# Two-layer trunk: differential attention with gMLP, then gated recurrence, each with SwiGLU

A Trainium2 kernel in Tile, and a series of changes to it. Each change is traced through the code, then its result is given.

The kernel runs two layers over a 256-by-2048 activation held in four `h` tiles: an even layer with differential attention and a gated MLP, an odd layer with a gated recurrence evaluated level by level, and a feed-forward block after each. Weights arrive by DMA into `raw` tiles; the scalar engine copies them to `whi` and the vector engine forms the remainder `wlo`, so that three matmuls per block approximate a float32 product in PSUM. Attention, the spatial gate and the scans are Python generators; `tick()` interleaves them with the weight streams, except the second half of the spatial gate, which a plain loop runs to its end. Tiles come from pools whose tags own a fixed number of slots, and the framework tracks reads and writes of each tile and inserts every wait. `final_block` applies the last residual, the normalisation and the gain, and stores the output from `fo`.

## The inputs

The reference program's inputs, by name, type and shape:

~~~text
x: float32 [1, 256, 2048]
mix_norm: float32 [2, 2048]
even_w_in: float32 [1, 2048, 5120]
even_w_out: float32 [1, 2048, 2048]
diff_lq1: float32 [1, 64]
diff_lk1: float32 [1, 64]
diff_lq2: float32 [1, 64]
diff_lk2: float32 [1, 64]
diff_subln: float32 [1, 128]
gmlp_ln_g: float32 [1, 1024]
gmlp_ln_b: float32 [1, 1024]
gmlp_w_s: float32 [1, 8, 128, 128]
gmlp_b_s: float32 [1, 8, 128]
hgrn_w_in: float32 [1, 2048, 10240]
hgrn_w_out: float32 [1, 2048, 2048]
hgrn_lower_bounds: float32 [2, 2, 2048]
hgrn_g_norm: float32 [1, 2048]
ffn_norm: float32 [2, 2048]
ffn_w_gate: float32 [2, 2048, 5632]
ffn_w_up: float32 [2, 2048, 5632]
ffn_w_down: float32 [2, 5632, 2048]
final_norm: float32 [2048]
~~~

## The kernel

This version passes the check below.

~~~python
import math
from contextlib import ExitStack
import numpy as np
import concourse.bass as bass
import concourse.tile as tile
from concourse import mybir
from concourse.masks import make_identity
from concourse._compat import with_exitstack
F32 = mybir.dt.float32
F32R = mybir.dt.float32r
U8 = mybir.dt.uint8
BF16 = mybir.dt.bfloat16
AF = mybir.ActivationFunctionType
ALU = mybir.AluOpType
AX = mybir.AxisListType
PSUM = bass.MemoryType.PSUM
P = 128
S = 256
D = 2048
NB = 512
KG = 4
HID = 5632
HEADS_A = 8
HEADS_C = 16
EPS = 1e-6
LAM_INIT = 0.8 - 0.6 * math.exp(-0.3 * 0)
GELU_C = math.sqrt(2.0 / math.pi)
LEVELS = (1, 2, 4, 8, 16, 32, 64)
SM_MIX, SM_FFN, SM_GN, SM_LB, SM_BS, SM_SUB, SM_COS, SM_SIN = 0, 32, 64, 80, 144, 152, 153, 169
SM_N = 185
def _ap(base, offset, dims):
    return bass.AP(base.tensor, base.offset + offset, [list(base.ap[0])] + [list(d) for d in dims])
AHEAD = 400
ALIGN = 128
WLO_BUFS = 2
class Lazy:
    def __init__(self, makers=()):
        self.makers = list(makers)
        self.made = []
    def get(self, i):
        while len(self.made) <= i:
            self.made.append(self.makers[len(self.made)]())
        return self.made[i]
class Groups:
    def __init__(self, halves):
        self.halves = halves
    def get(self, i):
        return self.halves.get(2 * i + 1)
@with_exitstack
def trunk(ctx: ExitStack, tc: tile.TileContext, ins, out):
    nc = tc.nc
    const = ctx.enter_context(tc.tile_pool(name="const", bufs=1))
    small = ctx.enter_context(tc.tile_pool(name="small", bufs=4))
    align = ctx.enter_context(tc.tile_pool(name="align", bufs=1))
    align.tile([P, ALIGN // 4], F32, name="pad")
    wpool = ctx.enter_context(tc.tile_pool(name="wpool", bufs=3))
    hpool = ctx.enter_context(tc.tile_pool(name="hpool", bufs=4))
    xpool = ctx.enter_context(tc.tile_pool(name="xpool", bufs=4))
    tmp = ctx.enter_context(tc.tile_pool(name="tmp", bufs=3))
    psum = {}
    psum_scope = ExitStack()
    def banks(name, **counts):
        psum_scope.close()
        psum.clear()
        for tag, n in counts.items():
            psum[tag] = psum_scope.enter_context(
                tc.tile_pool(name=f"ps_{tag}_{name}", bufs=n, space=PSUM, reuse_waits="tile"))
    def bank(tag, shape, name):
        return psum[tag].tile(shape, F32, tag=tag, name=name)
    ctx.callback(lambda: psum_scope.close())
    banks("e", tr=2, sc=2, mm=4)
    sm = const.tile([P, SM_N], F32, name="sm")
    nc.scalar.dma_start(sm, ins["smalls"])
    ident = const.tile([P, P], F32, name="ident")
    make_identity(nc, ident)
    mhalf = const.tile([P, 4], F32, name="mhalf")
    nc.gpsimd.memset(mhalf, -0.5)
    warm = const.tile([P, 4], F32, name="warm")
    nc.scalar.activation(warm, mhalf, AF.Exp)
    marks = {}
    pieces = []
    def tick():
        while pieces:
            try:
                next(pieces[0])
                return
            except StopIteration:
                pieces.pop(0)
    def finish_pieces():
        while pieces:
            tick()
    def stream(w, nbs, kgs, xs, name, after=None, fine=False, by_block=False, ahead=True):
        pss = [[bank("mm", [P, NB], f"{name}{nb}_ps{b}") for b in range(2)] for nb in nbs]
        last = len(kgs) - 1
        held = []
        xs.get(0)
        for i, kg, nb, ps in [(i, kg, nb, ps) for i, kg in enumerate(kgs) for nb, ps in zip(nbs, pss)]:
            raw = wpool.tile([P, KG, NB], F32, tag="raw", name=f"{name}_raw{i}")
            whi = wpool.tile([P, KG, NB], F32R, tag="whi", name=f"{name}_whi{i}")
            wlo = wpool.tile([P, KG, NB], F32R, tag="wlo", name=f"{name}_wlo{i}", bufs=WLO_BUFS)
            step = 1 if fine and i == 0 else KG
            for k in range(0, KG, step):
                d = slice(k, k + step)
                nc.sync.dma_start(raw[:, d], w[nb, kg, :, d])
                with ExitStack() as order:
                    if not fine:
                        order.enter_context(tc.high_priority(offset=AHEAD))
                    elif i == 0 and k > 0:
                        order.enter_context(tc.issue_after(marks["act"]))
                        order.enter_context(tc.issue_after(marks["dve"]))
                    nc.scalar.copy(whi[:, d], raw[:, d])
                    nc.vector.tensor_tensor(wlo[:, d], raw[:, d], whi[:, d].bitcast(F32), op=ALU.subtract)
            if ahead and i < last:
                xs.get(i + 1)
            held.append((i, xs.get(i), whi, wlo))
            if by_block and i == last - 1:
                continue
            order = [(g, k, b) for g in held for k in range(KG) for b in range(2)]
            if by_block and i == last:
                order = [(g, k, b) for b in range(2) for g in held for k in range(KG)]
            held = []
            for n, ((j, (xh, xl), hi, lo), k, b) in enumerate(order):
                sl = slice(b * P, (b + 1) * P)
                first = j == 0 and k == 0
                end = j == last and k == KG - 1
                nc.tensor.matmul(ps[b], xh[:, k, sl], hi[:, k, :], start=first, stop=False)
                nc.tensor.matmul(ps[b], xh[:, k, sl], lo[:, k, :], start=False, stop=False)
                nc.tensor.matmul(ps[b], xl[:, k, sl], hi[:, k, :], start=False, stop=end)
                if n == KG - 1:
                    if after is not None:
                        after(nb, i, False)
                    tick()
            if after is not None:
                after(nb, i, True)
            tick()
        return pss
    def at_end(f):
        return lambda nb, i, end: f(i) if end else None
    def sumsq(t, ss, col, name):
        for b in range(2):
            junk = tmp.tile([P, NB], BF16, tag="junk", name=f"{name}_j{b}", bufs=2)
            nc.scalar.activation(junk, t[:, b, :], AF.Square, accum_out=ss[:, b, col:col + 1])
    def rsqrt(ms, n, name):
        r = small.tile([P, n], F32, tag="rstd", name=f"{name}_rstd")
        nc.gpsimd.tensor_tensor(r, ms, mhalf[:, :n], op=ALU.pow)
        return r
    def rsqrt_mean(total, n, width, name):
        ms = small.tile([P, width], F32, tag="ms", name=f"{name}_ms")
        nc.vector.tensor_scalar(ms, total, 1.0 / n, EPS, op0=ALU.mult, op1=ALU.add)
        return rsqrt(ms, width, name)
    def halves_T(src, pool, tag, name, gains=None):
        xt = []
        def half(h):
            if not xt:
                xt.append(pool.tile([P, 2, KG, S], F32R, tag=tag, name=f"{name}_x"))
            xh, xl = xt[0][:, 0], xt[0][:, 1]
            tp = bank("tr", [P, 2, S], f"{name}_tp{h}")
            for c in range(2):
                f0 = (h * 2 + c) * P
                for b in range(2):
                    nc.tensor.transpose(tp[:, c, b * P:(b + 1) * P], src[:, b, f0:f0 + P], ident)
            if gains is None:
                d = slice(h * 2, h * 2 + 2)
                nc.scalar.copy(xh[:, d, :], tp)
                nc.vector.tensor_tensor(xl[:, d, :], tp, xh[:, d, :].bitcast(F32), op=ALU.subtract)
            else:
                for c in range(2):
                    k = h * 2 + c
                    g = gains[k]
                    marks["act"] = nc.scalar.activation(xh[:, k, :], tp[:, c, :], AF.Copy, scale=g).ins
                    marks["dve"] = nc.vector.scalar_tensor_tensor(
                        out=xl[:, k, :], in0=tp[:, c, :], scalar=g, in1=xh[:, k, :].bitcast(F32),
                        op0=ALU.mult, op1=ALU.subtract).ins
            return xh, xl
        return [lambda: half(0), lambda: half(1)]
    def to_T(*args):
        a, b = halves_T(*args)
        a()
        return b()
    def gain_cols(base, nb):
        return [sm[:, base + nb * 4 + c:base + nb * 4 + c + 1] for c in range(4)]
    def mean_square(tiles, name):
        ss = small.tile([P, 2, 4], F32, tag="ss", name=f"{name}_ss")
        r = []
        def add(nb):
            sumsq(tiles[nb], ss, nb, f"{name}_{nb}")
            if nb == 3:
                tot = small.tile([P, 2], F32, tag="tot", name=f"{name}_tot")
                nc.vector.tensor_reduce(tot, ss, axis=AX.X, op=ALU.add)
                r.append(rsqrt_mean(tot, D, 2, name))
        return add, r
    h = []
    def norm(base, name, load=False):
        state = []
        def make(nb, half):
            if half == 0:
                if load:
                    t = hpool.tile([P, 2, NB], F32, tag="h", name=f"h{nb}")
                    for c in range(4) if nb == 0 else (slice(0, NB),):
                        f = slice(c * P, (c + 1) * P) if nb == 0 else c
                        q = nc.scalar if nb == 0 and c % 2 else nc.sync
                        q.dma_start(t[:, :, f], ins["x"][:, nb * NB + f.start:nb * NB + f.stop].rearrange("(b p) f -> p b f", p=P))
                    h.append(t)
                if nb == 0:
                    state.extend(mean_square(h, name))
                parts[nb] = halves_T(h[nb], xpool, "xT", f"{name}{nb}", gain_cols(base, nb))
            x = parts[nb][half]()
            if half == 1 and not load:
                state[0](nb)
            return x
        parts = {}
        xs = Lazy([lambda nb=nb, half=half: make(nb, half) for nb in range(4) for half in range(2)])
        def squares(nb, i, end):
            if not end:
                return
            with tc.issue_after(marks["act"]):
                state[0](i)
        return xs, lambda: state[1][0], squares
    ALLK = [0, 1, 2, 3]
    def residual(nb, pd):
        for b in range(2):
            nc.vector.tensor_tensor(h[nb][:, b, :], pd[b], h[nb][:, b, :], op=ALU.add)
    P1, P2, P3, P4, P5, P6, P7 = range(7)
    PAIRS = "NSNSNSNN"
    def gate_up(l, j, xs, combos, fx, name, plain, after):
        pattern = "N" * 8 if plain else PAIRS
        bk = [bank("mm", [P, NB], f"{name}_ps{i}") for i in range(4 if plain else 7)]
        uses = {"S": [P1, P2, P3, P6, P7, P4, P5], "N": [0, 1, 2, 3] if plain else [P2, P4, P5, P3]}
        seen, final = set(), {b: p for p in range(8) for b in uses[pattern[p]]}
        def product(b, p, x, w, end):
            (xh, xl), (hi, lo) = x, w
            nc.tensor.matmul(bk[b], xh, hi, start=b not in seen, stop=False)
            nc.tensor.matmul(bk[b], xh, lo, start=False, stop=False)
            nc.tensor.matmul(bk[b], xl, hi, start=False, stop=end and final[b] == p)
            seen.add(b)
        for p in range(8):
            raw = wpool.tile([P, 4, NB], F32, tag="raw", name=f"{name}_raw{p}")
            whi = wpool.tile([P, 4, NB], F32R, tag="whi", name=f"{name}_whi{p}")
            wlo = wpool.tile([P, 4, NB], F32R, tag="wlo", name=f"{name}_wlo{p}", bufs=WLO_BUFS)
            nc.sync.dma_start(raw, ins["w_gu"][l][j, p])
            fast = pattern[p] == "S"
            with tc.high_priority(offset=AHEAD):
                d = slice(0, 3 if fast else 4)
                nc.scalar.copy(whi[:, d], raw[:, d])
                if fast:
                    t = fx.tile([P, 4, NB], F32, tag="t", name=f"{name}_t{p}")
                    thi = fx.tile([P, 4, NB], F32R, tag="thi", name=f"{name}_thi{p}")
                    tlo = fx.tile([P, 4, NB], F32R, tag="tlo", name=f"{name}_tlo{p}")
                    nc.vector.tensor_tensor(t[:, 0:2], raw[:, 0:3:2], raw[:, 3:4].broadcast_to([P, 2, NB]), op=ALU.add)
                    nc.vector.tensor_tensor(t[:, 2], t[:, 0], raw[:, 2], op=ALU.add)
                    nc.vector.tensor_tensor(t[:, 3], t[:, 2], raw[:, 1], op=ALU.add)
                    nc.scalar.copy(thi, t)
                nc.vector.tensor_tensor(wlo[:, d], raw[:, d], whi[:, d].bitcast(F32), op=ALU.subtract)
                if fast:
                    nc.vector.tensor_tensor(tlo, t, thi.bitcast(F32), op=ALU.subtract)
            xs.get(min(p + 1, 7))
            xh, xl = xs.get(p)
            k0 = p % 2 * 2
            def x(c, b):
                s = slice(b * P, (b + 1) * P)
                return xh[:, k0 + c, s], xl[:, k0 + c, s]
            def w(i):
                return whi[:, i], wlo[:, i]
            if plain:
                for b, c, i in ((0, 0, 0), (0, 1, 1), (1, 0, 0), (1, 1, 1), (2, 0, 3), (2, 1, 2), (3, 0, 3), (3, 1, 2)):
                    product(b, p, x(c, b % 2), w(i), c == 1)
                    if (b, c) == (1, 1):
                        tick()
            elif fast:
                def sums(i):
                    return combos[p][0][:, i], combos[p][1][:, i]
                def tw(i):
                    return thi[:, i], tlo[:, i]
                product(P1, p, x(0, 0), w(0), True)
                product(P2, p, x(1, 0), w(1), True)
                product(P3, p, sums(2), w(2), True)
                product(P6, p, sums(1), tw(2), True)
                product(P7, p, sums(3), tw(1), True)
                product(P4, p, x(1, 1), tw(3), True)
                product(P5, p, sums(0), tw(0), True)
            else:
                for c in range(2):
                    product(P2, p, x(c, 0), w(c), c == 1)
                for c in range(2):
                    product(P4, p, x(c, 1), w(c), c == 1)
                for c in range(2):
                    product(P5, p, x(c, 1), w(3 - c), c == 1)
                for c in range(2):
                    product(P3, p, (combos[p][0][:, c], combos[p][1][:, c]), w(3 - c), c == 1)
            after(p, bk)
            tick()
        return bk
    def make_combos(xs, cp, combos, name):
        for p in range(8):
            xh, xl = xs.get(p)
            xt = _ap(xh, 0, [[KG * S, 2], [S, KG], [1, S]]).bitcast(F32)
            k0 = p % 2 * 2
            n = 4 if PAIRS[p] == "S" else 2
            c = [cp.tile([P, n, P], F32R, tag=f"c{p}{i}", name=f"{name}_c{p}{i}", bufs=1) for i in range(2)]
            parts = tmp.tile([P, 2, n, P], F32, tag="hh", name=f"{name}_cp{p}", bufs=2)
            def x(k, b):
                return xt[:, :, k0 + k, b * P:(b + 1) * P]
            if n == 4:
                nc.vector.tensor_tensor(parts[:, :, 0], x(0, 1), x(1, 1), op=ALU.subtract)
                nc.vector.tensor_tensor(parts[:, :, 1], parts[:, :, 0], x(0, 0), op=ALU.subtract)
                nc.vector.tensor_tensor(parts[:, :, 2], parts[:, :, 1], x(1, 0), op=ALU.add)
                nc.vector.tensor_tensor(parts[:, :, 3], x(0, 0), x(0, 1), op=ALU.subtract)
            else:
                for k in range(2):
                    nc.vector.tensor_tensor(parts[:, :, k], x(k, 0), x(k, 1), op=ALU.subtract)
            nc.vector.tensor_tensor(parts[:, 0], parts[:, 0], parts[:, 1], op=ALU.add)
            nc.scalar.copy(c[0], parts[:, 0])
            nc.vector.tensor_tensor(c[1], parts[:, 0], c[0].bitcast(F32), op=ALU.subtract)
            combos.append(c)
            yield
    def ffn(l, xs, rstd, following):
        with tc.tile_pool(name=f"hT{l}", bufs=3, reuse_waits="tile") as hp:
            scope = ExitStack()
            fx = scope.enter_context(tc.tile_pool(name=f"fx{l}", bufs=1, reuse_waits="tile"))
            combos = []
            def r(b):
                return rstd()[:, b:b + 1]
            def silu(g, src, b, n):
                sg = fx.tile([P, NB], F32, tag="u", name=f"{n}_s{b}", bufs=3)
                nc.scalar.activation(sg, src, AF.Sigmoid, scale=r(b))
                nc.vector.scalar_tensor_tensor(out=g, in0=src, scalar=r(b), in1=sg, op0=ALU.mult, op1=ALU.mult)
            def gated(out, src, b, g):
                nc.vector.scalar_tensor_tensor(out=out, in0=src, scalar=r(b), in1=g, op0=ALU.mult, op1=ALU.mult)
            for blocks in (range(0, 2), range(2, 5), range(5, 8), range(8, 11)):
                halves = Lazy()
                for j in blocks:
                    n = f"f{l}_{j}"
                    plain = j == 0
                    if plain:
                        pieces.append(make_combos(xs, fx, combos, f"x{l}"))
                    elif j == 1:
                        finish_pieces()
                    early = {}
                    gs = [tmp.tile([P, NB], F32, tag="sg", name=f"{n}_g{b}", bufs=2) for b in range(2)]
                    def after(p, bk):
                        if p in (1, 3) and halves.makers:
                            halves.get(len(halves.makers) - (2 if p == 1 else 1))
                        if not plain and p == PAIRS.rindex("S"):
                            with tc.high_priority(offset=2 * AHEAD):
                                u1, u2, u3 = [fx.tile([P, NB], F32, tag="u", name=f"{n}_u{i}", bufs=3) for i in range(3)]
                                nc.scalar.copy(u1, bk[P1])
                                nc.vector.tensor_tensor(u2, bk[P6], u1, op=ALU.add)
                                nc.vector.tensor_tensor(u3, bk[P7], u2, op=ALU.add)
                                early["u"] = u1, u2, u3
                    bk = gate_up(l, j, xs, combos, fx, n, plain, after)
                    hh = tmp.tile([P, 2, NB], F32, tag="hh", name=f"{n}_hh", bufs=2)
                    with tc.high_priority(offset=2 * AHEAD):
                        if plain:
                            for b in range(2):
                                silu(gs[b], bk[b], b, n)
                                gated(hh[:, b], bk[2 + b], b, gs[b])
                        else:
                            u1, u2, u3 = early["u"]
                            nc.vector.tensor_tensor(gs[0], bk[P2], u1, op=ALU.add)
                            nc.vector.tensor_tensor(gs[1], bk[P4], u3, op=ALU.add)
                            nc.vector.tensor_tensor(hh[:, 0], bk[P5], u2, op=ALU.subtract)
                            nc.vector.tensor_tensor(hh[:, 1], bk[P5], u3, op=ALU.subtract)
                            nc.vector.tensor_tensor(hh[:, 0], bk[P3], hh[:, 0], op=ALU.add)
                            for b in range(2):
                                silu(gs[b], gs[b], b, n)
                            for b in range(2):
                                gated(hh[:, b], hh[:, b], b, gs[b])
                    halves.makers.extend(halves_T(hh, hp, "hT", f"{n}T"))
                last = blocks[0] == 8
                if last:
                    scope.close()
                    if l == 1:
                        final_tiles(scope)
                end = len(blocks) - 1
                def late(nb, i, done):
                    if (nb, i, done) == (0, 0, True):
                        halves.get(2 * end)
                    if (nb, i, done) == (1, 0, False):
                        halves.get(2 * end + 1)
                def finish(nb, pd):
                    if last and l == 1:
                        final_block(nb, pd)
                    else:
                        residual(nb, pd)
                name = f"f{l}d{blocks[0]}_"
                hts = Groups(halves)
                for nb, pd in enumerate(stream(ins["w_down"][l], [0, 1], list(blocks), hts, name, after=late, ahead=False)):
                    finish(nb, pd)
                for nb in (2, 3):
                    [pd] = stream(ins["w_down"][l], [nb], list(blocks), hts, name, after=following if last else None,
                                  by_block=last and l == 1 and nb == 3)
                    finish(nb, pd)
            scope.close()
    xs, rstd, squares = norm(SM_MIX, "e", load=True)
    even = ExitStack()
    ep = even.enter_context(tc.tile_pool(name="even", bufs=6, reuse_waits="tile"))
    cos = sm[:, SM_COS:SM_COS + 16].rearrange("p (b o d) -> p b o d", b=2, o=1).broadcast_to([P, 2, 8, 8])
    sin = sm[:, SM_SIN:SM_SIN + 16].rearrange("p (b o d) -> p b o d", b=2, o=1).broadcast_to([P, 2, 8, 8])
    def proj(nb, name, **kw):
        [ps] = stream(ins["even_w_in"], [nb], ALLK, Groups(xs), f"e_{name}", **kw)
        t = ep.tile([P, 2, NB], F32, tag="tok", name=f"e_{name}t")
        return ps, t
    def plain(nb, name, **kw):
        ps, t = proj(nb, name, **kw)
        for b in range(2):
            nc.vector.tensor_scalar(t[:, b, :], ps[b], rstd()[:, b:b + 1], None, op0=ALU.mult)
        return t
    def roped(nb, name, **kw):
        t = plain(nb, name, **kw)
        v = t.rearrange("p b (g d) -> p b g d", d=64)
        x1, x2 = v[:, :, :, 0:8], v[:, :, :, 8:16]
        r = [ep.tile([P, 2, 8, 8], F32, tag=f"rope{i}", name=f"e_{name}r{i}", bufs=1) for i in range(4)]
        nc.gpsimd.tensor_tensor(r[0], x1, cos, op=ALU.mult)
        nc.gpsimd.tensor_tensor(r[1], x2, sin, op=ALU.mult)
        nc.gpsimd.tensor_tensor(r[2], x2, cos, op=ALU.mult)
        nc.gpsimd.tensor_tensor(r[3], x1, sin, op=ALU.mult)
        nc.gpsimd.tensor_tensor(x1, r[0], r[1], op=ALU.subtract)
        nc.gpsimd.tensor_tensor(x2, r[2], r[3], op=ALU.add)
        return t
    def gelu(nb, name, **kw):
        ps, t = proj(nb, name, **kw)
        for b in range(2):
            yh = ep.tile([P, NB], F32, tag="yh", name=f"e_{name}yh{b}", bufs=2)
            nc.vector.tensor_scalar(yh, ps[b], rstd()[:, b:b + 1], 0.5, op0=ALU.mult, op1=ALU.mult)
            w = ep.tile([P, NB], F32, tag="gw", name=f"e_{name}w{b}", bufs=2)
            nc.scalar.activation(w, yh, AF.Square, scale=2.0)
            nc.vector.tensor_scalar(w, w, 0.044715, 1.0, op0=ALU.mult, op1=ALU.add)
            nc.vector.tensor_tensor(w, w, yh, op=ALU.mult)
            nc.scalar.activation(w, w, AF.Tanh, scale=2.0 * GELU_C)
            nc.vector.scalar_tensor_tensor(out=t[:, b, :], in0=w, scalar=1.0, in1=yh, op0=ALU.add, op1=ALU.mult)
        return t
    def attention(half, qt, kt, vt, o):
        qks, es, aTs = {}, {}, {}
        def cols(hh):
            return slice(hh * P, (hh + 1) * P)
        def t1(hh):
            n = f"a{half}_{hh}"
            tp = bank("tr", [P, 2, S], f"{n}_tp")
            for i, t in enumerate((qt, kt)):
                for b in range(2):
                    nc.tensor.transpose(tp[:, i, b * P:(b + 1) * P], t[:, b, cols(hh)], ident)
            hi = ep.tile([P, 2, S], F32R, tag="qkh", name=f"{n}_qkh", bufs=1)
            lo = ep.tile([P, 2, S], F32R, tag="qkl", name=f"{n}_qkl", bufs=1)
            nc.scalar.copy(hi, tp)
            nc.vector.tensor_tensor(lo, tp, hi.bitcast(F32), op=ALU.subtract)
            qks[hh] = (hi, lo)
        def s(hh):
            n = f"a{half}_{hh}"
            hi, lo = qks[hh]
            nz = small.tile([P, 2, 2], F32, tag="mx", name=f"{n}_nz")
            zs = small.tile([P, 2, 2], F32, tag="zs", name=f"{n}_zs")
            scs = [bank("sc", [P, 2, S], f"{n}_sc{c}") for c in range(2)]
            e2 = []
            for c in range(2):
                rows = slice(c * 64, (c + 1) * 64)
                for qb in range(2):
                    q = slice(qb * P, (qb + 1) * P)
                    nc.tensor.matmul(scs[c][:, qb, :], hi[rows, 0, q], hi[rows, 1, :], start=True, stop=False)
                    nc.tensor.matmul(scs[c][:, qb, :], hi[rows, 0, q], lo[rows, 1, :], start=False, stop=False)
                    nc.tensor.matmul(scs[c][:, qb, :], lo[rows, 0, q], hi[rows, 1, :], start=False, stop=True)
            for c in range(2):
                nc.vector.tensor_reduce(nz[:, c], scs[c], axis=AX.X, op=ALU.max)
                nc.vector.tensor_scalar(nz[:, c], nz[:, c], -0.125, None, op0=ALU.mult)
                e = ep.tile([P, 2, S], F32, tag="e", name=f"{n}_e{c}", bufs=3)
                for qb in range(2):
                    nc.scalar.activation(e[:, qb, :], scs[c][:, qb, :], AF.Exp, bias=nz[:, c, qb:qb + 1],
                                         scale=0.125, accum_out=zs[:, c, qb:qb + 1])
                e2.append(e)
            nc.vector.reciprocal(zs, zs)
            nc.vector.tensor_scalar(zs[:, 1], zs[:, 1], neglam, None, op0=ALU.mult)
            a = e2[0]
            for qb in range(2):
                nc.vector.tensor_scalar(a[:, qb, :], a[:, qb, :], zs[:, 0, qb:qb + 1], None, op0=ALU.mult)
                nc.vector.scalar_tensor_tensor(out=a[:, qb, :], in0=e2[1][:, qb, :], scalar=zs[:, 1, qb:qb + 1],
                                               in1=a[:, qb, :], op0=ALU.mult, op1=ALU.add)
            es[hh] = a
        def t2(hh):
            n = f"a{half}_{hh}"
            tp2 = bank("tr", [P, 2, S], f"{n}_tp2")
            for qb in range(2):
                for kc in range(2):
                    nc.tensor.transpose(tp2[:, kc, qb * P:(qb + 1) * P], es[hh][:, qb, kc * P:(kc + 1) * P], ident)
            aTs[hh] = ep.tile([P, 2, S], F32, tag="aT", name=f"{n}_aT", bufs=2)
            nc.scalar.copy(aTs[hh], tp2)
        def v(hh):
            n = f"a{half}_{hh}"
            av = bank("sc", [P, 2, P], f"{n}_av")
            for qb in range(2):
                for kc in range(2):
                    nc.tensor.matmul(av[:, qb, :], aTs[hh][:, kc, qb * P:(qb + 1) * P], vt[:, kc, cols(hh)],
                                     start=kc == 0, stop=kc == 1)
            ss = small.tile([P, 2], F32, tag="ss2", name=f"{n}_ss")
            for qb in range(2):
                junk = tmp.tile([P, P], BF16, tag="junk", name=f"{n}_j{qb}", bufs=2)
                nc.scalar.activation(junk, av[:, qb, :], AF.Square, accum_out=ss[:, qb:qb + 1])
            r = rsqrt_mean(ss, P, 2, n)
            nc.vector.tensor_tensor(o[:, :, cols(hh)], av, r.unsqueeze(2).broadcast_to([P, 2, P]), op=ALU.mult)
        for step in ([(t1, 0)], [(s, 0)], [(t1, 1)], [(t2, 0)], [(s, 1)], [(v, 0), (t1, 2)], [(t2, 1)], [(s, 2)],
                     [(v, 1), (t1, 3)], [(t2, 2)], [(s, 3)], [(v, 2)], [(t2, 3)], [(v, 3)]):
            for f, hh in step:
                f(hh)
            yield
    o = []
    neglam = subg = None
    for half in range(2):
        qt = roped(half, f"q{half}", **(dict(fine=True, after=squares) if half == 0 else {}))
        if half == 0:
            lamv = ep.tile([P, 4, 64], F32, tag="lamv", name="lamv", bufs=1)
            nc.sync.dma_start(lamv, ins["lam_vecs"].rearrange("(o a) d -> o a d", o=1).broadcast_to([P, 4, 64]))
            lamp = ep.tile([P, 2, 64], F32, tag="lamp", name="lamp", bufs=1)
            nc.vector.tensor_tensor(lamp, lamv[:, 0::2, :], lamv[:, 1::2, :], op=ALU.mult)
            lams = const.tile([P, 2], F32, name="lams")
            nc.vector.tensor_reduce(lams, lamp, axis=AX.X, op=ALU.add)
            lame = const.tile([P, 2], F32, name="lame")
            nc.scalar.activation(lame, lams, AF.Exp)
            neglam = const.tile([P, 1], F32, name="neglam")
            nc.vector.tensor_tensor(neglam, lame[:, 1:2], lame[:, 0:1], op=ALU.subtract)
            nc.vector.tensor_scalar(neglam, neglam, -LAM_INIT, None, op0=ALU.add)
            subg = const.tile([P, 1], F32, name="subg")
            nc.vector.tensor_scalar(subg, sm[:, SM_SUB:SM_SUB + 1], 1.0 - LAM_INIT, None, op0=ALU.mult)
            wsT = ep.tile([P, 8, P], F32, tag="wsT", name="wsT", bufs=1)
            nc.sync.dma_start(wsT, ins["w_sT"])
            lng = ep.tile([P, 1024], F32, tag="lng", name="lng", bufs=1)
            nc.sync.dma_start(lng, ins["ln_g"].rearrange("(o f) -> o f", o=1).broadcast_to([P, 1024]))
            lnb = ep.tile([P, 1024], F32, tag="lnb", name="lnb", bufs=1)
            nc.sync.dma_start(lnb, ins["ln_b"].rearrange("(o f) -> o f", o=1).broadcast_to([P, 1024]))
        kt = roped(2 + half, f"k{half}")
        vt = plain(4 + half, f"v{half}")
        finish_pieces()
        ot = ep.tile([P, 2, NB], F32, tag="o", name=f"oa{half}", bufs=4)
        o.append(ot)
        pieces.append(attention(half, qt, kt, vt, ot))
    vb = [gelu(8 + half, f"b{half}") for half in range(2)]
    for b in range(2):
        st = small.tile([P, 2, 6], F32, tag="bn", name=f"bn{b}")
        for half in range(2):
            nc.vector.bn_stats(st[:, half, :], vb[half][:, b, :])
        mv = small.tile([P, 2], F32, tag="mv", name=f"mv{b}")
        nc.vector.bn_aggr(mv, st)
        r = small.tile([P, 1], F32, tag="lnr", name=f"lnr{b}")
        nc.vector.tensor_scalar(r, mv[:, 1:2], EPS, None, op0=ALU.add)
        nc.gpsimd.tensor_tensor(r, r, mhalf[:, 0:1], op=ALU.pow)
        for half in range(2):
            v = vb[half][:, b, :]
            f = slice(half * NB, (half + 1) * NB)
            nc.vector.tensor_scalar(v, v, mv[:, 0:1], r, op0=ALU.subtract, op1=ALU.mult)
            nc.gpsimd.tensor_tensor(v, v, lng[:, f], op=ALU.mult)
            nc.gpsimd.tensor_tensor(v, v, lnb[:, f], op=ALU.add)
    def spatial(half, u, ob, later=0):
        for _ in range(later):
            yield
        for gp in range(2):
            sv = bank("sc", [P, 2, 2, P], f"sv{half}_{gp}")
            for gi in range(2):
                g = half * 4 + gp * 2 + gi
                c = slice((gp * 2 + gi) * P, (gp * 2 + gi + 1) * P)
                nc.tensor.matmul(sv[:, gi], wsT[:, g, :], vb[half][:, :, c], start=True, stop=True)
            for gi in range(2):
                g = half * 4 + gp * 2 + gi
                c = slice((gp * 2 + gi) * P, (gp * 2 + gi + 1) * P)
                nc.vector.scalar_tensor_tensor(out=ob[:, :, c], in0=sv[:, gi], scalar=sm[:, SM_BS + g:SM_BS + g + 1],
                                               in1=u[:, :, c], op0=ALU.add, op1=ALU.mult)
            yield
    for half in range(2):
        o.append(ep.tile([P, 2, NB], F32, tag="o", name=f"ob{half}", bufs=4))
    xo = Lazy([lambda i=i: to_T(o[i], xpool, "xT", f"eo{i}", [subg[:, 0:1]] * 4 if i < 2 else None) for i in range(4)])
    u = gelu(6, "u0")
    finish_pieces()
    pieces.append(spatial(0, u, o[2], later=2))
    def early(i):
        if i == 2:
            finish_pieces()
        if i < 3:
            xo.get(i)
    u = gelu(7, "u1", after=at_end(early))
    for _ in spatial(1, u, o[3]):
        pass
    xs, rstd, _ = norm(SM_FFN, "f0")
    for nb in range(4):
        [pd] = stream(ins["even_w_out"], [nb], ALLK, xo, "eout",
                      after=at_end(lambda i: i < 3 and xs.get(2 * i + 1)) if nb == 3 else None)
        if nb == 0:
            even.close()
        residual(nb, pd)
    xs1, rstd1, _ = norm(SM_MIX + 16, "c")
    banks("f0", tr=1, mm=7)
    def following(nb, i, end):
        at = {(2, 0, True): 0, (2, 1, False): 1, (2, 1, True): 2, (2, 2, False): 3, (3, 0, True): 4, (3, 1, True): 5}
        if (nb, i, end) in at:
            xs1.get(at[nb, i, end])
    ffn(0, xs, rstd, following)
    xs, rstd = xs1, rstd1
    banks("c", tr=2, sc=2, mm=4)
    odd = ExitStack()
    op = odd.enter_context(tc.tile_pool(name="odd", bufs=2, reuse_waits="tile"))
    def proj_c(nb, name, **kw):
        return stream(ins["hgrn_w_in"], [nb], ALLK, Groups(xs), f"c_{name}", **kw)[0]
    def gated(ps, t, times_x):
        for b in range(2):
            r = rstd()[:, b:b + 1]
            nc.scalar.activation(t[:, b, :], ps[b], AF.Sigmoid, scale=r)
            if times_x:
                nc.vector.scalar_tensor_tensor(out=t[:, b, :], in0=ps[b], scalar=r, in1=t[:, b, :],
                                               op0=ALU.mult, op1=ALU.mult)
    def scan_pair(pair, qt, ft, vt, o):
        n = f"s{pair}"
        hc = (pair % 2) * 2
        qs = op.tile([P, 2, S], F32, tag="qs", name=f"{n}_qs", bufs=1)
        F = op.tile([P, 2, 2, S], F32, tag="F", name=f"{n}_F")
        Q = op.tile([P, 2, 2, S], F32, tag="Q", name=f"{n}_Q")
        K = op.tile([P, 2, 2, S], F32, tag="K", name=f"{n}_K")
        kd = op.tile([P, 2, S], F32, tag="kd", name=f"{n}_kd", bufs=1)
        A = op.tile([P, 2, 2, S], F32, tag="A", name=f"{n}_A")
        def transposed(t, name):
            tp = bank("tr", [P, 2, S], f"{n}_{name}")
            for i in range(2):
                for b in range(2):
                    nc.tensor.transpose(tp[:, i, b * P:(b + 1) * P], t[:, b, (hc + i) * P:(hc + i + 1) * P], ident)
            return tp
        nc.scalar.copy(qs, transposed(qt, "tq"))
        for d in (1, 0):
            tp = transposed(ft[1 - d], f"tf{d}")
            for i in range(2):
                hd = pair * 2 + i
                nc.vector.tensor_scalar(F[:, d, i, :], tp[:, i, :], omlb[:, 1 - d, hd:hd + 1], lb[:, 1 - d, hd:hd + 1],
                                        op0=ALU.mult, op1=ALU.add)
            nc.vector.tensor_scalar(K[:, 1 - d], F[:, d], -1.0, 1.0, op0=ALU.mult, op1=ALU.add)
        nc.vector.tensor_tensor(Q, qs.unsqueeze(1).broadcast_to([P, 2, 2, S]), F, op=ALU.mult)
        nc.gpsimd.tensor_tensor(kd, K[:, 0], K[:, 1], op=ALU.add)
        yield
        yield
        def scores(name, stat, mov):
            sc = bank("sc", [P, 2, 2, P], f"{n}_{name}")
            for i in range(2):
                for b in range(2):
                    nc.tensor.matmul(sc[:, i, b, :], stat(i, b), mov(i, b), start=True, stop=True)
            return sc
        def mask(j):
            return masks[:, j, :].unsqueeze(1).unsqueeze(1).broadcast_to([P, 2, 2, P])
        diag = _ap(A, 0, [[512, 2], [384, 2], [1, P]])
        sc = scores("ld", lambda i, b: kd[:, i, b * P:(b + 1) * P], lambda i, b: qs[:, i, b * P:(b + 1) * P])
        nc.vector.tensor_copy(diag, sc)
        yield
        L = S
        for m in LEVELS:
            npair = P // (2 * m)
            dims = [[2 * m, S // m], [2 * S + m, 2], [1, m]]
            def comb(X, i, b):
                return _ap(X, i * S + b * P, [[2 * m, npair], [2 * S + m, 2], [1, m]])
            kc = op.tile([P, 2, S], F32, tag="kc", name=f"{n}_kc{m}")
            nc.scalar.copy(kc, _ap(K, 0, dims))
            sc = scores(f"l{m}", lambda i, b: kc[:, i, b * P:(b + 1) * P], lambda i, b: comb(Q, i, b))
            for X, t_off, t_dir in ((K, 2 * L + 1, -2 * L - 1), (Q, 1, 2 * L - 1)):
                by = _ap(F, t_off, [[2, L], [t_dir, 2], [0, m]])
                nc.vector.tensor_tensor(_ap(X, 0, dims), _ap(X, 0, dims), by, op=ALU.mult)
            if m < 64:
                nc.vector.tensor_tensor(_ap(F, 0, [[1, 2 * L]]), _ap(F, 0, [[2, 2 * L]]), _ap(F, 1, [[2, 2 * L]]), op=ALU.mult)
                L //= 2
            nc.vector.copy_predicated(diag, mask(LEVELS.index(m)), sc)
            yield
        sc = scores("lx", lambda i, b: K[:, b, i, b * P:(b + 1) * P], lambda i, b: Q[:, 1 - b, i, (1 - b) * P:(2 - b) * P])
        nc.scalar.copy(_ap(A, P, [[512, 2], [P, 2], [1, P]]), sc)
        yield
        av = bank("sc", [P, 2, 2, P], f"{n}_av")
        for i in range(2):
            for b in range(2):
                for s in range(2):
                    nc.tensor.matmul(av[:, b, i, :], A[:, i, s, b * P:(b + 1) * P], vt[:, s, (hc + i) * P:(hc + i + 1) * P],
                                     start=s == 0, stop=s == 1)
        nc.scalar.copy(o[:, :, hc * P:(hc + 2) * P].rearrange("p b (h d) -> p b h d", h=2), av)
    def scan(hg, qt, ft, vt, ot):
        a, b = [scan_pair(hg * 2 + pr, qt, ft, vt, ot) for pr in range(2)]
        for _ in range(2):
            next(a)
            yield
        active = [b, a]
        while active:
            for g in list(active):
                if next(g, "done") == "done":
                    active.remove(g)
                yield
        add_o[0](hg)
    masks = lb = omlb = None
    add_o = []
    o = []
    for hg in range(4):
        ps = proj_c(12 + hg, f"i{hg}")
        vt = op.tile([P, 2, NB], F32, tag="v", name=f"v{hg}")
        for b in range(2):
            nc.scalar.activation(vt[:, b, :], ps[b], AF.Copy, scale=rstd()[:, b:b + 1])
        if hg == 0:
            mraw = op.tile([P, 8, P], F32, tag="Q", name="mraw")
            nc.scalar.dma_start(mraw[:, 0:7], ins["masks"])
            masks = op.tile([P, 7, P], U8, tag="masks", name="masks", bufs=1)
            nc.gpsimd.tensor_copy(masks, mraw[:, 0:7])
            lraw = sm[:, SM_LB:SM_LB + 64].rearrange("p (d l h) -> p d l h", d=2, l=2)
            lmx = const.tile([P, 2, 16], F32, name="lmx")
            nc.vector.tensor_tensor(lmx, lraw[:, :, 0], lraw[:, :, 1], op=ALU.max)
            lex = const.tile([P, 2, 2, 16], F32, name="lex")
            for l in range(2):
                nc.vector.tensor_tensor(lex[:, :, l], lraw[:, :, l], lmx, op=ALU.subtract)
            nc.scalar.activation(lex, lex, AF.Exp)
            lsum = const.tile([P, 2, 16], F32, name="lsum")
            nc.vector.tensor_tensor(lsum, lex[:, :, 0], lex[:, :, 1], op=ALU.add)
            nc.vector.reciprocal(lsum, lsum)
            for l in range(2):
                nc.vector.tensor_tensor(lex[:, :, l], lex[:, :, l], lsum, op=ALU.mult)
            lb = const.tile([P, 2, 16], F32, name="lb")
            nc.vector.tensor_tensor(lb, lex[:, :, 0], lex[:, :, 1], op=ALU.add)
            nc.vector.tensor_tensor(lb, lb, lex[:, :, 0], op=ALU.subtract)
            omlb = const.tile([P, 2, 16], F32, name="omlb")
            nc.vector.tensor_scalar(omlb, lb, -1.0, 1.0, op0=ALU.mult, op1=ALU.add)
        qt = op.tile([P, 2, NB], F32, tag="q", name=f"q{hg}", bufs=1)
        gated(proj_c(hg, f"q{hg}"), qt, True)
        ft = []
        for d in range(2):
            ps = proj_c(4 + 4 * d + hg, f"f{d}{hg}")
            t = op.tile([P, 2, NB], F32, tag=f"f{d}", name=f"f{d}_{hg}", bufs=1)
            if d == 0:
                finish_pieces()
            gated(ps, t, False)
            ft.append(t)
        ot = op.tile([P, 2, NB], F32, tag="o", name=f"o{hg}", bufs=4)
        o.append(ot)
        if hg == 0:
            add_o.extend(mean_square(o, "o"))
        pieces.append(scan(hg, qt, ft, vt, ot))
    xo = Lazy()
    gts = []
    def early(i):
        if i < 3:
            xo.get(i)
    for nb in range(4):
        ps = proj_c(16 + nb, f"g{nb}", after=at_end(early) if nb == 3 else None)
        gt = tmp.tile([P, 2, NB], F32, tag="hh", name=f"g{nb}t", bufs=2)
        gated(ps, gt, True)
        if nb == 3:
            finish_pieces()
        nc.vector.tensor_tensor(o[nb], gt, o[nb], op=ALU.mult)
        xo.makers.append(lambda nb=nb: to_T(o[nb], xpool, "xT", f"co{nb}", gain_cols(SM_GN, nb)))
    ro = add_o[1][0]
    xs, rstd, _ = norm(SM_FFN + 16, "f1")
    for nb in range(4):
        [pd] = stream(ins["hgrn_w_out"], [nb], ALLK, xo, "cout",
                      after=at_end(lambda i: i < 3 and xs.get(2 * i + 1)) if nb == 3 else None)
        if nb == 0:
            odd.close()
        for b in range(2):
            nc.vector.scalar_tensor_tensor(out=h[nb][:, b, :], in0=pd[b], scalar=ro[:, b:b + 1], in1=h[nb][:, b, :],
                                           op0=ALU.mult, op1=ALU.add)
    banks("f1", tr=1, mm=7)
    def final_tiles(scope):
        nonlocal fn, fo, fss, pre
        fp = scope.enter_context(tc.tile_pool(name="fin", bufs=1, reuse_waits="tile"))
        fn = fp.tile([P, D], F32, name="fn")
        nc.scalar.dma_start(fn, ins["final_norm"].rearrange("(o f) -> o f", o=1).broadcast_to([P, D]))
        fo = fp.tile([P, 2, D], F32, name="fo")
        fss = fp.tile([P, 2, 4], F32, name="fss")
        pre = fp.tile([P, 2], F32, name="pre")
    fn = fo = fss = pre = None
    def final_block(nb, pd):
        f = slice(nb * NB, (nb + 1) * NB)
        if nb < 3:
            residual(nb, pd)
            sumsq(h[nb], fss, nb, f"fin_{nb}")
            for b in range(2):
                nc.gpsimd.tensor_tensor(fo[:, b, f], h[nb][:, b, :], fn[:, f], op=ALU.mult)
            if nb == 2:
                nc.vector.tensor_reduce(pre, fss[:, :, 0:3], axis=AX.X, op=ALU.add)
                nc.vector.tensor_scalar(pre, pre, 1.0 / D, EPS, op0=ALU.mult, op1=ALU.add)
            return
        for b in range(2):
            t = h[nb][:, b, :]
            nc.vector.tensor_tensor(t, pd[b], t, op=ALU.add)
            junk = tmp.tile([P, NB], BF16, tag="junk", name=f"fin_3_j{b}", bufs=2)
            nc.scalar.activation(junk, t, AF.Square, accum_out=fss[:, b, 3:4])
            ms = small.tile([P, 1], F32, tag="ms", name=f"fin_ms{b}")
            nc.vector.scalar_tensor_tensor(out=ms, in0=fss[:, b, 3:4], scalar=1.0 / D, in1=pre[:, b:b + 1],
                                           op0=ALU.mult, op1=ALU.add)
            r = rsqrt(ms, 1, f"fin{b}")
            nc.vector.tensor_scalar(fo[:, b, 0:NB], fo[:, b, 0:NB], r, None, op0=ALU.mult)
            nc.scalar.activation(fo[:, b, NB:2 * NB], fo[:, b, NB:2 * NB], AF.Copy, scale=r)
            nc.sync.dma_start(out[b * P:(b + 1) * P, 0:2 * NB], fo[:, b, 0:2 * NB])
            nc.vector.scalar_tensor_tensor(out=fo[:, b, f], in0=t, scalar=r, in1=fn[:, f], op0=ALU.mult, op1=ALU.mult)
            nc.scalar.activation(fo[:, b, 2 * NB:3 * NB], fo[:, b, 2 * NB:3 * NB], AF.Copy, scale=r)
            nc.sync.dma_start(out[b * P:(b + 1) * P, 2 * NB:], fo[:, b, 2 * NB:])
    ffn(1, xs, rstd, None)
def _blocks(w):
    k, n = w.shape
    return np.ascontiguousarray(w.reshape(k // (P * KG), KG, P, n // NB, NB).transpose(3, 0, 2, 1, 4))
def _pairs(gate, up):
    k, n = gate.shape
    g, u = [w.reshape(k // (2 * P), 2, P, n // NB, NB).transpose(3, 0, 2, 1, 4) for w in (gate, up)]
    return np.ascontiguousarray(np.concatenate([g, u[:, :, :, ::-1]], axis=3))
def _cols(a):
    a = np.asarray(a)
    a = a.reshape(-1, a.shape[-1] // P, P)
    return a.transpose(2, 0, 1).reshape(P, -1)
def _rope_tables():
    half = 8
    inv = np.float32(500000.0) ** (-np.arange(half, dtype=np.float32) / np.float32(half))
    ang = np.arange(S, dtype=np.float32)[:, None] * inv.astype(np.float32)[None, :]
    def lay(t):
        return t.astype(np.float32).reshape(2, P, half).transpose(1, 0, 2).reshape(P, 2 * half)
    return lay(np.cos(ang)), lay(np.sin(ang))
def _masks():
    i = np.arange(P)
    out = np.zeros((P, 7, P), np.float32)
    for j, m in enumerate(LEVELS):
        out[:, j] = (i[:, None] // (2 * m) == i[None, :] // (2 * m)) & (i[:, None] // m != i[None, :] // m)
    return out
def _arrays(i):
    i = {k: np.asarray(v) for k, v in i.items()}
    cos, sin = _rope_tables()
    smalls = np.concatenate([
        _cols(i["mix_norm"]), _cols(i["ffn_norm"]), _cols(i["hgrn_g_norm"]), _cols(i["hgrn_lower_bounds"]),
        _cols(i["gmlp_b_s"][0]), _cols(i["diff_subln"]), cos, sin], axis=1)
    assert smalls.shape == (P, SM_N)
    a = {
        "x": np.ascontiguousarray(i["x"][0]),
        "smalls": np.ascontiguousarray(smalls),
        "lam_vecs": np.concatenate([i["diff_lq1"], i["diff_lk1"], i["diff_lq2"], i["diff_lk2"]], axis=0),
        "w_sT": np.ascontiguousarray(i["gmlp_w_s"][0].transpose(2, 0, 1)),
        "ln_g": np.ascontiguousarray(i["gmlp_ln_g"][0]),
        "ln_b": np.ascontiguousarray(i["gmlp_ln_b"][0]),
        "masks": _masks(),
        "final_norm": np.ascontiguousarray(i["final_norm"]),
        "even_w_in": _blocks(i["even_w_in"][0]),
        "even_w_out": _blocks(i["even_w_out"][0]),
        "hgrn_w_in": _blocks(i["hgrn_w_in"][0]),
        "hgrn_w_out": _blocks(i["hgrn_w_out"][0]),
    }
    for l in range(2):
        a[f"w_down{l}"] = _blocks(i["ffn_w_down"][l])
        a[f"w_gu{l}"] = _pairs(i["ffn_w_gate"][l], i["ffn_w_up"][l])
    return a
def kernel(**inputs):
    import concourse.bacc as bacc
    from concourse.bass_utils import run_bass_kernel_spmd
    nc = bacc.Bacc("TRN2", target_bir_lowering=False, num_devices=1)
    arrays = _arrays(inputs)
    ins = {k: nc.dram_tensor(f"in_{k}", a.shape, mybir.dt.from_np(a.dtype), kind="ExternalInput").ap()
           for k, a in arrays.items()}
    for k in ("gu", "down"):
        ins[f"w_{k}"] = [ins[f"w_{k}{l}"] for l in range(2)]
    out = nc.dram_tensor("out_0", (S, D), F32, kind="ExternalOutput").ap()
    with tile.TileContext(nc) as tc:
        trunk(tc, ins, out)
    r = run_bass_kernel_spmd(nc, [{f"in_{k}": a for k, a in arrays.items()}], core_ids=[0])
    return r.results[0]["out_0"].reshape(1, S, D)
~~~

## The check

Each version is built for the chip and then run in the instruction-level simulator with its race detector on. The run must end, and the outputs must be finite and agree with the reference within bounds. A version can fail by a data race (a PSUM bank conflict among them), a semaphore race, a deadlock, NaN or inf, wrong values, a read of memory that it has not written, or a refusal by the build. The simulator fills memory that was never written with NaN and refuses most reads of bytes that still belong to an earlier tile. Tile gives a tile its slot at its first write; tiles of one tag take their slots in the order in which the code first writes them, while other ready work may be reordered; a deadlock over slots is found when the kernel is built.

## Change 1, to the kernel above

~~~diff
--- before.py
+++ after.py
@@ -778,12 +778,13 @@
             nc.vector.scalar_tensor_tensor(out=ms, in0=fss[:, b, 3:4], scalar=1.0 / D, in1=pre[:, b:b + 1],
                                            op0=ALU.mult, op1=ALU.add)
             r = rsqrt(ms, 1, f"fin{b}")
+            half = slice(NB, 2 * NB + NB // 2)
+            rest = slice(2 * NB + NB // 2, D)
+            nc.scalar.activation(fo[:, b, half], fo[:, b, half], AF.Copy, scale=r)
             nc.vector.tensor_scalar(fo[:, b, 0:NB], fo[:, b, 0:NB], r, None, op0=ALU.mult)
-            nc.scalar.activation(fo[:, b, NB:2 * NB], fo[:, b, NB:2 * NB], AF.Copy, scale=r)
-            nc.sync.dma_start(out[b * P:(b + 1) * P, 0:2 * NB], fo[:, b, 0:2 * NB])
-            nc.vector.scalar_tensor_tensor(out=fo[:, b, f], in0=t, scalar=r, in1=fn[:, f], op0=ALU.mult, op1=ALU.mult)
-            nc.scalar.activation(fo[:, b, 2 * NB:3 * NB], fo[:, b, 2 * NB:3 * NB], AF.Copy, scale=r)
-            nc.sync.dma_start(out[b * P:(b + 1) * P, 2 * NB:], fo[:, b, 2 * NB:])
+            nc.sync.dma_start(out[b * P:(b + 1) * P, 0:half.stop], fo[:, b, 0:half.stop])
+            nc.vector.tensor_scalar(fo[:, b, rest], fo[:, b, rest], r, None, op0=ALU.mult)
+            nc.scalar.dma_start(out[b * P:(b + 1) * P, rest], fo[:, b, rest])
     ffn(1, xs, rstd, None)
 def _blocks(w):
     k, n = w.shape
@@ -818,6 +819,7 @@
     assert smalls.shape == (P, SM_N)
     a = {
         "x": np.ascontiguousarray(i["x"][0]),
+        "x0": np.ascontiguousarray(i["x"][0][:, :NB].reshape(2, P, 4, P).transpose(2, 1, 0, 3)),
         "smalls": np.ascontiguousarray(smalls),
         "lam_vecs": np.concatenate([i["diff_lq1"], i["diff_lk1"], i["diff_lq2"], i["diff_lk2"]], axis=0),
         "w_sT": np.ascontiguousarray(i["gmlp_w_s"][0].transpose(2, 0, 1)),
~~~

The change rewrites the last block of `final_block` so that `fo` is scaled and stored as the ranges `0:NB`, `half` and `rest`, with the final store on the scalar queue, and adds an `x0` array to the inputs. Two things are to be checked: whether each store starts only after every scaling of its columns, and whether all columns of `fo[:, b, rest]` hold gained values when `tensor_scalar` reads them.

`half` is columns 512 to 1279 and `rest` is 1280 to 2047. The first store reads 0 to 1279, which the `nc.scalar.activation` on `half` and the `nc.vector.tensor_scalar` on `0:NB` write; the second reads exactly what the `tensor_scalar` on `rest` writes. Both stores stand after these writers in code and overlap them on `fo`, so the tracked dependencies hold each store until they complete.

Gained values enter `fo` through `nc.gpsimd.tensor_tensor(fo[:, b, f], h[nb][:, b, :], fn[:, f], op=ALU.mult)`, which runs for `nb < 3` and covers columns 0 to 1535. For `nb == 3` the diff deletes the instruction with `out=fo[:, b, f]`, the writer of 1536 to 2047. The `tensor_scalar` on `rest` takes 768 columns as input: 256 are written, 512 are not.

`final_tiles` opens `fin` after `scope.close()` has retired `fx`, so unwritten bytes of `fo` still belong to earlier tiles. The simulator refuses the read at `b` 0. A chip would scale stale bytes and store them as output.

Verdict: it reads memory that it has not written, or goes out of bounds.

Result: the version read memory that it had not written, or went out of bounds.

~~~text
RuntimeError: Attempt to read data for sbuf tensor fo_16255 (id: 2022) accessed memory that's potentially conflicting with
  - x1_c50_12037 (line 299, id: 1472)
~~~

## Change 2, to the kernel above

~~~diff
--- before.py
+++ after.py
@@ -15,6 +15,7 @@
 AX = mybir.AxisListType
 PSUM = bass.MemoryType.PSUM
 P = 128
+H = P // 2
 S = 256
 D = 2048
 NB = 512
@@ -626,7 +627,7 @@
                                         op0=ALU.mult, op1=ALU.add)
             nc.vector.tensor_scalar(K[:, 1 - d], F[:, d], -1.0, 1.0, op0=ALU.mult, op1=ALU.add)
         nc.vector.tensor_tensor(Q, qs.unsqueeze(1).broadcast_to([P, 2, 2, S]), F, op=ALU.mult)
-        nc.gpsimd.tensor_tensor(kd, K[:, 0], K[:, 1], op=ALU.add)
+        nc.vector.tensor_tensor(kd, K[:, 0], K[:, 1], op=ALU.add)
         yield
         yield
         def scores(name, stat, mov):
@@ -643,13 +644,25 @@
         yield
         L = S
         for m in LEVELS:
-            npair = P // (2 * m)
             dims = [[2 * m, S // m], [2 * S + m, 2], [1, m]]
-            def comb(X, i, b):
-                return _ap(X, i * S + b * P, [[2 * m, npair], [2 * S + m, 2], [1, m]])
+            def comb(X, i, t0):
+                if m == H:
+                    return _ap(X, i * S + t0 + (2 * S if t0 % P else 0), [[1, m]])
+                return _ap(X, i * S + t0, [[2 * m, H // (2 * m)], [2 * S + m, 2], [1, m]])
             kc = op.tile([P, 2, S], F32, tag="kc", name=f"{n}_kc{m}")
             nc.scalar.copy(kc, _ap(K, 0, dims))
-            sc = scores(f"l{m}", lambda i, b: kc[:, i, b * P:(b + 1) * P], lambda i, b: comb(Q, i, b))
+            if m == 1:
+                qc = tmp.tile([P, 2, S], F32, tag="sg", name=f"{n}_qc", bufs=2)
+                nc.scalar.copy(qc, _ap(Q, 0, dims))
+            sc = bank("sc", [P, 2, 2, P], f"{n}_l{m}")
+            for i in range(2):
+                for b in range(2):
+                    for half in range(2):
+                        s0 = half * H
+                        t0 = H - s0 if m == H else s0
+                        q = qc[:, i, b * P + t0:b * P + t0 + H] if m == 1 else comb(Q, i, b * P + t0)
+                        nc.tensor.matmul(sc[s0:s0 + H, i, b, t0:t0 + H], kc[:, i, b * P + s0:b * P + s0 + H], q,
+                                         start=True, stop=True)
             for X, t_off, t_dir in ((K, 2 * L + 1, -2 * L - 1), (Q, 1, 2 * L - 1)):
                 by = _ap(F, t_off, [[2, L], [t_dir, 2], [0, m]])
                 nc.vector.tensor_tensor(_ap(X, 0, dims), _ap(X, 0, dims), by, op=ALU.mult)
@@ -691,8 +704,8 @@
         if hg == 0:
             mraw = op.tile([P, 8, P], F32, tag="Q", name="mraw")
             nc.scalar.dma_start(mraw[:, 0:7], ins["masks"])
-            masks = op.tile([P, 7, P], U8, tag="masks", name="masks", bufs=1)
-            nc.gpsimd.tensor_copy(masks, mraw[:, 0:7])
+            masks = op.tile([P, 8, P], U8, tag="masks", name="masks", bufs=1)
+            nc.gpsimd.tensor_copy(masks[:, 0:7], mraw[:, 0:7])
             lraw = sm[:, SM_LB:SM_LB + 64].rearrange("p (d l h) -> p d l h", d=2, l=2)
             lmx = const.tile([P, 2, 16], F32, name="lmx")
             nc.vector.tensor_tensor(lmx, lraw[:, :, 0], lraw[:, :, 1], op=ALU.max)
~~~

The change computes each level's scores in `scan_pair` as 64-by-64 matmuls, copies `Q` into `qc` at level 1, moves the `kd` add to `nc.vector` and widens `masks`. Two things are to be checked: whether every byte of `sc` that `copy_predicated` reads was written for that tile, and whether `comb` with `t0` addresses the same `Q` elements as the full-width pattern, `m == H` included.

Each `sc` tile is `[P, 2, 2, P]` in float32, one 2 KiB bank. Per `(i, b)` two matmuls write `sc[s0:s0 + H, i, b, t0:t0 + H]`. For `m` below 64, rows 0 to 63 get columns 0 to 63 and rows 64 to 127 get columns 64 to 127; for `m == H` the other two quarters are written. That is 8192 of 16384 elements per block, while `copy_predicated(diag, mask(LEVELS.index(m)), sc)` takes all of `sc` as input.

In `comb`, for `m` below 64 a step of 64 is a whole number of `2 * m` pairs, so `H // (2 * m)` pairs from there are the second half of the full-width pattern. At `m == H`, columns 64 to 127 start at `2 * S + i * S + t0`, which is that pattern's second direction. The addressing holds.

At level 1 the predicated copy reads half a bank that still belongs to the bank's earlier tile, and the simulator refuses it. A chip would not be harmed: `_masks` is zero in those quarters, so `diag` keeps its values there.

Verdict: it reads memory that it has not written, or goes out of bounds.

Result: the version read memory that it had not written, or went out of bounds.

~~~text
RuntimeError: Attempt to read data for psum tensor s0_l1_8334 (id: 250) accessed memory that's potentially conflicting with
  - f0d8_0_ps1_7144 (line 70, id: 216)
~~~

## Change 3, to the kernel above

~~~diff
--- before.py
+++ after.py
@@ -626,7 +626,7 @@
                                         op0=ALU.mult, op1=ALU.add)
             nc.vector.tensor_scalar(K[:, 1 - d], F[:, d], -1.0, 1.0, op0=ALU.mult, op1=ALU.add)
         nc.vector.tensor_tensor(Q, qs.unsqueeze(1).broadcast_to([P, 2, 2, S]), F, op=ALU.mult)
-        nc.gpsimd.tensor_tensor(kd, K[:, 0], K[:, 1], op=ALU.add)
+        nc.vector.tensor_tensor(kd, K[:, 0], K[:, 1], op=ALU.add)
         yield
         yield
         def scores(name, stat, mov):
@@ -691,8 +691,8 @@
         if hg == 0:
             mraw = op.tile([P, 8, P], F32, tag="Q", name="mraw")
             nc.scalar.dma_start(mraw[:, 0:7], ins["masks"])
-            masks = op.tile([P, 7, P], U8, tag="masks", name="masks", bufs=1)
-            nc.gpsimd.tensor_copy(masks, mraw[:, 0:7])
+            masks = op.tile([P, 8, P], U8, tag="masks", name="masks", bufs=1)
+            nc.gpsimd.tensor_copy(masks[:, 0:7], mraw[:, 0:7])
             lraw = sm[:, SM_LB:SM_LB + 64].rearrange("p (d l h) -> p d l h", d=2, l=2)
             lmx = const.tile([P, 2, 16], F32, name="lmx")
             nc.vector.tensor_tensor(lmx, lraw[:, :, 0], lraw[:, :, 1], op=ALU.max)
~~~

The change moves the add that forms `kd` from `nc.gpsimd` to `nc.vector` and allocates `masks` with eight planes, of which the copy fills seven. Two things are to be checked: whether the single `kd` slot can pass between the interleaved `scan_pair` generators without a circular wait, and whether every plane of `masks` that `mask(j)` selects is written.

`kd` has `bufs=1`. `scan` calls `next(a)` twice and then alternates `[b, a]`, so the code writes `b`'s `kd` before `a`'s `ld` scores read the first one. `b`'s add waits until the four `ld` matmuls of `a` have read the slot; `b`'s `qs`, also one slot, waits on the same matmuls. They need `a`'s `kd` and `qs`, both written in `a`'s first step, and one of two `sc` banks, and nothing of `b`. As ready work they may go ahead of `b`'s add, so the chain ends at `a`. A following scan is appended only after `finish_pieces()` has emitted all of this one.

`LEVELS` has seven entries, so `LEVELS.index(m)` runs from 0 to 6. The DMA fills `mraw[:, 0:7]` from `ins["masks"]`, and the copy fills `masks[:, 0:7]` with the same shape. `mask(j)` takes `masks[:, j, :]`, so it selects only filled planes; plane 7 is allocated and no level reads it.

Verdict: it passes the check.

Result: the version passed the check.

## Change 4, on top of change 3

~~~diff
--- before.py
+++ after.py
@@ -649,7 +649,11 @@
                 return _ap(X, i * S + b * P, [[2 * m, npair], [2 * S + m, 2], [1, m]])
             kc = op.tile([P, 2, S], F32, tag="kc", name=f"{n}_kc{m}")
             nc.scalar.copy(kc, _ap(K, 0, dims))
-            sc = scores(f"l{m}", lambda i, b: kc[:, i, b * P:(b + 1) * P], lambda i, b: comb(Q, i, b))
+            if m == 1:
+                qc = tmp.tile([P, 2, S], F32, tag="sg", name=f"{n}_qc", bufs=2)
+                nc.scalar.copy(qc, _ap(Q, 0, dims))
+            sc = scores(f"l{m}", lambda i, b: kc[:, i, b * P:(b + 1) * P],
+                        lambda i, b: qc[:, i, b * P:(b + 1) * P] if m == 1 else comb(Q, i, b))
             for X, t_off, t_dir in ((K, 2 * L + 1, -2 * L - 1), (Q, 1, 2 * L - 1)):
                 by = _ap(F, t_off, [[2, L], [t_dir, 2], [0, m]])
                 nc.vector.tensor_tensor(_ap(X, 0, dims), _ap(X, 0, dims), by, op=ALU.mult)
~~~

The change copies `Q` at level 1 into a contiguous tile `qc`, taken from the `sg` tag of `tmp`, and uses it as the moving operand in place of `comb(Q, i, b)`. Two things are to be checked: whether `qc[:, i, b * P:(b + 1) * P]` holds the elements of `comb(Q, i, b)` in the same order, and whether the two `sg` slots are free when the interleaved scans write `qc`.

At `m == 1`, `dims` is `[[2, 256], [513, 2], [1, 1]]`. The copy puts source offset 2j + 513d at flat position 2j + d of `qc`: direction 0 at even positions and direction 1, which starts at 512, at odd ones. `qc[:, i, b * P:(b + 1) * P]` starts at 256i + 128b, and `comb(Q, i, b)` starts there too with `[[2, 64], [513, 2], [1, 1]]`, so the 128 elements and their order agree. The multiply that rescales `Q` stands after the copy and waits for its read.

A `qc` is 2048 bytes per partition, as are the `[P, NB]` tiles `gs` of the same tag. The `gs` tiles of `ffn(0, ...)` are last read in `gated`, emitted before any scan. The four matmuls that read a `qc` follow its copy in the same generator step, so no reader stands behind a later `sg` write. `a` and `b` take one slot each; the next scan's `a` waits only for four matmuls already emitted. No circle forms.

Verdict: it passes the check.

Result: the version passed the check.

## Change 5, to the kernel above

~~~diff
--- before.py
+++ after.py
@@ -69,15 +69,27 @@
         return psum[tag].tile(shape, F32, tag=tag, name=name)
     ctx.callback(lambda: psum_scope.close())
     banks("e", tr=2, sc=2, mm=4)
+    x0 = hpool.tile([P, 2, NB], F32, tag="h", name="h0")
     sm = const.tile([P, SM_N], F32, name="sm")
+    def load_x0(q, c):
+        q.dma_start(x0[:, :, c * P:(c + 1) * P], ins["x0"][c])
+    load_x0(nc.scalar, 0)
     nc.scalar.dma_start(sm, ins["smalls"])
+    load_x0(nc.scalar, 1)
     ident = const.tile([P, P], F32, name="ident")
     make_identity(nc, ident)
     mhalf = const.tile([P, 4], F32, name="mhalf")
     nc.gpsimd.memset(mhalf, -0.5)
     warm = const.tile([P, 4], F32, name="warm")
     nc.scalar.activation(warm, mhalf, AF.Exp)
+    load_x0(nc.scalar, 2)
+    load_x0(nc.scalar, 3)
     marks = {}
+    def busy(n, name):
+        t = bank("sc", [P, NB], name)
+        for i in range(n):
+            nc.tensor.matmul(t[:, 0:P], ident, ident, start=True, stop=True)
+    busy(5, "busy0")
     pieces = []
     def tick():
         while pieces:
@@ -93,26 +105,36 @@
         pss = [[bank("mm", [P, NB], f"{name}{nb}_ps{b}") for b in range(2)] for nb in nbs]
         last = len(kgs) - 1
         held = []
-        xs.get(0)
+        if not fine:
+            xs.get(0)
         for i, kg, nb, ps in [(i, kg, nb, ps) for i, kg in enumerate(kgs) for nb, ps in zip(nbs, pss)]:
             raw = wpool.tile([P, KG, NB], F32, tag="raw", name=f"{name}_raw{i}")
             whi = wpool.tile([P, KG, NB], F32R, tag="whi", name=f"{name}_whi{i}")
             wlo = wpool.tile([P, KG, NB], F32R, tag="wlo", name=f"{name}_wlo{i}", bufs=WLO_BUFS)
             step = 1 if fine and i == 0 else KG
-            for k in range(0, KG, step):
+            start = fine and i == 0
+            def split(k, whi=whi, wlo=wlo, raw=raw, step=step, start=start):
                 d = slice(k, k + step)
-                nc.sync.dma_start(raw[:, d], w[nb, kg, :, d])
                 with ExitStack() as order:
                     if not fine:
                         order.enter_context(tc.high_priority(offset=AHEAD))
-                    elif i == 0 and k > 0:
+                    elif start:
                         order.enter_context(tc.issue_after(marks["act"]))
                         order.enter_context(tc.issue_after(marks["dve"]))
                     nc.scalar.copy(whi[:, d], raw[:, d])
                     nc.vector.tensor_tensor(wlo[:, d], raw[:, d], whi[:, d].bitcast(F32), op=ALU.subtract)
-            if ahead and i < last:
-                xs.get(i + 1)
-            held.append((i, xs.get(i), whi, wlo))
+            for k in range(0, KG, step):
+                nc.sync.dma_start(raw[:, k:k + step], w[nb, kg, :, k:k + step])
+            if start:
+                x = xs.halves.get(0)
+                busy(2, "busy1")
+            for k in range(0, 2 if start else KG, step):
+                split(k)
+            if not start:
+                if ahead and i < last:
+                    xs.get(i + 1)
+                x = xs.get(i)
+            held.append((i, x, whi, wlo))
             if by_block and i == last - 1:
                 continue
             order = [(g, k, b) for g in held for k in range(KG) for b in range(2)]
@@ -120,6 +142,12 @@
                 order = [(g, k, b) for b in range(2) for g in held for k in range(KG)]
             held = []
             for n, ((j, (xh, xl), hi, lo), k, b) in enumerate(order):
+                if start and (k, b) == (2, 0):
+                    xs.get(0)
+                    split(2)
+                    split(3)
+                    if ahead:
+                        xs.get(1)
                 sl = slice(b * P, (b + 1) * P)
                 first = j == 0 and k == 0
                 end = j == last and k == KG - 1
@@ -195,11 +223,9 @@
         def make(nb, half):
             if half == 0:
                 if load:
-                    t = hpool.tile([P, 2, NB], F32, tag="h", name=f"h{nb}")
-                    for c in range(4) if nb == 0 else (slice(0, NB),):
-                        f = slice(c * P, (c + 1) * P) if nb == 0 else c
-                        q = nc.scalar if nb == 0 and c % 2 else nc.sync
-                        q.dma_start(t[:, :, f], ins["x"][:, nb * NB + f.start:nb * NB + f.stop].rearrange("(b p) f -> p b f", p=P))
+                    t = x0 if nb == 0 else hpool.tile([P, 2, NB], F32, tag="h", name=f"h{nb}")
+                    if nb > 0:
+                        nc.sync.dma_start(t, ins["x"][:, nb * NB:(nb + 1) * NB].rearrange("(b p) f -> p b f", p=P))
                     h.append(t)
                 if nb == 0:
                     state.extend(mean_square(h, name))
@@ -778,12 +804,13 @@
             nc.vector.scalar_tensor_tensor(out=ms, in0=fss[:, b, 3:4], scalar=1.0 / D, in1=pre[:, b:b + 1],
                                            op0=ALU.mult, op1=ALU.add)
             r = rsqrt(ms, 1, f"fin{b}")
+            half = slice(NB, 2 * NB + NB // 2)
+            rest = slice(2 * NB + NB // 2, D)
+            nc.scalar.activation(fo[:, b, half], fo[:, b, half], AF.Copy, scale=r)
             nc.vector.tensor_scalar(fo[:, b, 0:NB], fo[:, b, 0:NB], r, None, op0=ALU.mult)
-            nc.scalar.activation(fo[:, b, NB:2 * NB], fo[:, b, NB:2 * NB], AF.Copy, scale=r)
-            nc.sync.dma_start(out[b * P:(b + 1) * P, 0:2 * NB], fo[:, b, 0:2 * NB])
-            nc.vector.scalar_tensor_tensor(out=fo[:, b, f], in0=t, scalar=r, in1=fn[:, f], op0=ALU.mult, op1=ALU.mult)
-            nc.scalar.activation(fo[:, b, 2 * NB:3 * NB], fo[:, b, 2 * NB:3 * NB], AF.Copy, scale=r)
-            nc.sync.dma_start(out[b * P:(b + 1) * P, 2 * NB:], fo[:, b, 2 * NB:])
+            nc.sync.dma_start(out[b * P:(b + 1) * P, 0:half.stop], fo[:, b, 0:half.stop])
+            nc.vector.tensor_scalar(fo[:, b, rest], fo[:, b, rest], r, None, op0=ALU.mult)
+            nc.scalar.dma_start(out[b * P:(b + 1) * P, rest], fo[:, b, rest])
     ffn(1, xs, rstd, None)
 def _blocks(w):
     k, n = w.shape
@@ -818,6 +845,7 @@
     assert smalls.shape == (P, SM_N)
     a = {
         "x": np.ascontiguousarray(i["x"][0]),
+        "x0": np.ascontiguousarray(i["x"][0][:, :NB].reshape(2, P, 4, P).transpose(2, 1, 0, 3)),
         "smalls": np.ascontiguousarray(smalls),
         "lam_vecs": np.concatenate([i["diff_lq1"], i["diff_lk1"], i["diff_lq2"], i["diff_lk2"]], axis=0),
         "w_sT": np.ascontiguousarray(i["gmlp_w_s"][0].transpose(2, 0, 1)),
~~~

The change loads the first block from a new `x0` input, adds `busy` matmuls, interleaves the first group's `split` calls with its matmuls, and re-partitions the final scaling and stores of `fo`. Two things are to be checked: whether all columns of `fo[:, b, rest]` are written before `tensor_scalar` reads them, and whether `xs.get(0)`, `split(2)` and `split(3)` precede every matmul on `k >= 2`.

`rest` is columns 1280 to 2047. In `final_block` the blocks `nb` 0 to 2 write `fo` through `nc.gpsimd.tensor_tensor(fo[:, b, f], h[nb][:, b, :], fn[:, f], op=ALU.mult)`, columns 0 to 1535. At `nb` 3 the residual sum goes to `t`, a view of `h[nb]`, and the diff removes the `scalar_tensor_tensor` with `out=fo[:, b, f]` that carried it into columns 1536 to 2047. Of the 768 columns that `nc.vector.tensor_scalar(fo[:, b, rest], fo[:, b, rest], r, ...)` reads, 256 hold gained values and 512 were never written for `fo`.

In the first group `order` runs `k` outside `b`, so `(2, 0)` is its fifth entry. `xs.get(0)`, `split(2)` and `split(3)` run there ahead of its matmuls; the four earlier entries use `xs.halves.get(0)`, `split(0)` and `split(1)`. That place holds.

`fin` is opened after `scope.close()` retires `fx`, so the 512 columns are bytes of earlier tiles, and the simulator refuses the read at `b` 0. A chip would store scaled stale bytes.

Verdict: it reads memory that it has not written, or goes out of bounds.

Result: the version read memory that it had not written, or went out of bounds.

~~~text
RuntimeError: Attempt to read data for sbuf tensor fo_16264 (id: 2022) accessed memory that's potentially conflicting with
  - x1_c50_12046 (line 325, id: 1472)
~~~
